# A change to a kernel

A Trainium2 kernel in raw Bass. Each change is traced through the code before it is run; then its result is given, and at the end why.

## The inputs

From the reference program:

~~~python
D_MODEL = 2048
BATCH = 1
SEQ = 256
DEPTH = 1
CTX_LEN = 256
GRID_W = 64
A_HEADS = 8
A_DK = 128
A_DV = 128
A_WIDTH = A_HEADS * A_DK
B_WIDTH = 1024
CONV_W = 3
D_FF = 5632
CHUNK = 64
EPS = 1e-6
REC_COLS = 4 * A_WIDTH
IN_COLS = REC_COLS + A_WIDTH + 3 * B_WIDTH + 2 * D_MODEL
N_META = 16
BLOCK_Q = 128
SB_HEADS = 8
SB_HEAD_DIM = 128
SB_WIDTH = SB_HEADS * SB_HEAD_DIM
DIFF_HEADS = 8
DIFF_QK_DIM = 64
DIFF_V_DIM = 2 * DIFF_QK_DIM
DIFF_QK_WIDTH = DIFF_HEADS * 2 * DIFF_QK_DIM
DIFF_WIDTH = DIFF_HEADS * DIFF_V_DIM
MIX_WIDTH = SB_WIDTH + DIFF_WIDTH
IN_SIZES = (SB_WIDTH, SB_WIDTH, SB_WIDTH, SB_WIDTH,
            DIFF_QK_WIDTH, DIFF_QK_WIDTH, DIFF_WIDTH, DIFF_WIDTH)
IN_WIDTH = 4 * SB_WIDTH + 2 * DIFF_QK_WIDTH + 2 * DIFF_WIDTH
ROPE_THETA = 500000.0
ROT_DIM = DIFF_QK_DIM // 4
RMS_EPS = 1e-6
SUBLN_EPS = 1e-5
_drawn_inputs = setup_inputs
def setup_inputs(seed=0):
    out = dict(first_inputs(seed))
    for name, value in second_inputs(seed + 1).items():
        if name != "x":
            out[name + "_2"] = value
    return out
def setup_inputs(seed=0):
    import zlib
    import numpy as np
    out = dict(_drawn_inputs(seed))
    spreads = {}
    factors = {'ctx': 8.0,
     'c_ctx': 8.0,
     'norm1_g': 6.082,
     'lb_raw': 8.0,
     'a_norm_g': 8.0,
     'norm2_g': 8.0,
     'ffn_db': 8.0,
     'norm_w_2': 3.953,
     'q_norm_w_2': 8.0,
     'k_norm_w_2': 7.693,
     'lambda_q1_2': 4.045,
     'lambda_k1_2': 2.941,
     'subln_w_2': 8.0}
    for name, (base, spread) in spreads.items():
        noise = np.random.default_rng([zlib.crc32(name.encode()), seed]).standard_normal(out[name].shape)
        drawn = base * np.exp(spread * noise) if base else spread * noise
        out[name] = __import__('jax').numpy.asarray(drawn.astype(out[name].dtype))
    for name, factor in factors.items():
        out[name] = (out[name] * factor).astype(out[name].dtype)
    return out
~~~

## The kernel

This version passes the check below. Parts that the changes do not touch are left out, as marked.

~~~python
from contextlib import ExitStack
import numpy as np
import concourse.bass as bass
from concourse import mybir
F32 = mybir.dt.float32
F32R = mybir.dt.float32r
ACT = mybir.ActivationFunctionType
ALU = mybir.AluOpType
AX = mybir.AxisListType
P = 128
D = 2048
KD = D // P
T = 256
HEADS = 8
FF = 5632 // P
NMETA = 16
TA = T + NMETA
GRID = 64
EPS = 1e-6
SUBLN_EPS = 1e-5
LAM_INIT = 0.8 - 0.6
LEVELS = 8
TINY = 2.0 ** -64
NEG = -1e30
DT = 11
DH = 6
PHASES = [
    ("mod1", 8, "mmmm"),
    ("rec", 8, "ssss"),
    ("mix", 8, "smsmsmsm"),
    ("merge", 8, "sssmsssm"),
    ("out", 8, "smsm"),
    ("up", 22, "ssss"),
    ("down", 8, "ssssssss"),
    ("attn", 8, "ssssssss"),
    ("proj", 4, "ssss"),
]
UNIT0, SPLIT0 = {}, {}
_u = _s = 0
for _n, _it, _k in PHASES:
    UNIT0[_n], SPLIT0[_n] = _u, _s
    _u += _it * len(_k)
    _s += _it * _k.count("s")
ITERS = {n: it for n, it, _ in PHASES}
KINDS = {n: k for n, _, k in PHASES}
VCOLS = {}
# ... lines 47 to 52 left out
NVEC = _o
CCOLS = {}
# ... lines 55 to 66 left out
CHAIN = {"v_mod1": 6, "v_rec": 6, "v_mix": 36, "v_merge": 2, "v_up": 16, "v_attn": 26, "a_mix": 3, "a_attn": 4,
         "v_out": 15, "p_mix": 12, "p_merge": 6, "p_out": 3}
class Chain:
    def __init__(self, eng, sem):
        self.eng, self.sem, self.base, self.n, self.start = eng, sem, 0, 0, 0
    def enter(self, i, per):
        self.per, self.n, self.start = per, 0, self.base + i * per
    def leave(self, iters, name):
        assert self.n == self.per, f"CHAIN {name} {self.n}"
        self.base += iters * self.per
        self.n, self.start = 0, self.base
    def link(self, ins):
        self.n += 1
        ins.then_inc(self.sem, 1)
        self.eng.wait_ge(self.sem, self.start + self.n)
    def mark(self, ins):
        self.n += 1
        ins.then_inc(self.sem, 1)
    def wait(self):
        self.eng.wait_ge(self.sem, self.start + self.n)
    def wait_but_last(self):
        self.eng.wait_ge(self.sem, self.start + self.n - 1)
    def straight(self):
        self.base = self.base + self.n
        self.n, self.start = 0, self.base
def build(nc, xct, metat, vec, con1, con2, wts, wdown, park, outt):
    ctx = ExitStack()
    with ctx:
        base = 16512
        def at(name, kb, shape, dt=F32):
            return nc.alloc_sbuf_tensor_at(name, shape, dt, offset=base + int(kb * 1024))
        def sem(name):
            return ctx.enter_context(nc.semaphore(name))
        RAW = at("raw", 0, [P, 4, 16, P])
        HI = at("hi", 32, [P, 2, 16, P], F32R)
        LO = at("lo", 48, [P, 2, 16, P], F32R)
        HX = at("hx", 64, [P, 4, KD, T], F32R)
        YAB = at("yab", 96, [P, 4, HEADS, T], F32R)
        XC = at("xc", 128, [P, 2, KD, T])
# ... lines 106 to 110 left out
        ROW = at("row", 182, [P, 4, P])
        FG = at("fg", 144, [P, 2, HEADS, T])
        VT = at("vt", 160, [P, 2, HEADS * P])
        ST = at("st", 168, [P, 2, HEADS, P])
        QF = at("qf", 176, [P, HEADS, T])
        MRG = at("mrg", 144, [P, 2, KD, T], F32R)
        X1 = at("x1", 128, [P, KD, T])
        SH = at("sh", 96, [P, FF, T], F32R)
        SL = at("sl", 140, [P, FF, T], F32R)
        XF = at("xf", 64, [P, KD, T])
        U2 = at("u2", 96, [P, 2, KD, TA], F32R)
        MIX = at("mix", 130, [P, 2, 2 * HEADS, T], F32R)
# ... lines 123 to 125 left out
        VEC = at("vec", cbase, [P, NVEC])
        MODV = at("modv", cbase + 2.75, [P, 6 * KD, 2])
        AM1 = at("am1", cbase + 3.5, [P, KD, 2])
        AM2 = at("am2", cbase + 3.625, [P, KD])
        LBV = at("lbv", cbase + 3.6875, [P, 3, 16])
        CS = at("cs", cbase + 3.875, [P, KD, 2])
        ONESR = at("onesr", cbase + 4.0, [P, P])
        SMALL = at("small", cbase + 4.5, [P, 32])
        SG = at("sg", 128, [P, 2, 2, T])
        FC = at("fc", 132, [P, 2, T])
        LC = at("lc", 134, [P, 2, T])
        EXC = at("exc", 136, [P, 2, T])
        KDT = at("kdt", 138, [P, 4, P])
        VS = at("vs", 140, [P, 2, T])
        VCT = at("vct", 142, [P, 2, P])
        SGQ = at("sgq", 143, [P, T])
        ONE = at("one", 184, [P, T])
        AR = at("ar", 128, [P, 4, T])
# ... lines 144 to 146 left out
        QL = at("ql", 139, [P, 2, 2, T])
        KS = at("ks", 143, [P, T])
        TT1 = at("tt1", 184, [P, 3, P])
        SCT = at("sct", 185.5, [P, 2, 4, P])
        SC = at("sc", 189.5, [P, 2, T])
        QS = at("qs", 191.5, [P, 2, T])
        GS = at("gs", 193.5, [P, T])
        SGG = at("sgg", 194.5, [P, T])
        UP = at("up", 195.5, [P, T + 8])
        ON = at("on", 185.5, [P, 2, P])
        OSQ = at("osq", 186.5, [P, 2, P])
        YT = at("yt", 187.5, [P, T])
        SCB = at("scb", cbase + 4.625, [P, T])
        GA = at("ga", 184, [P, T])
        GB = at("gb", 185, [P, T])
# ... lines 162 to 164 left out
        ZERO = at("zero", 196.25, [P, T])
        RS2 = at("rs2", 187, [P, T])
        N2 = at("n2", 188, [P, 8, T])
        AT = at("at", 184, [P, 6, GRID + 2])
        CV = at("cv", 185.75, [P, T])
# ... lines 170 to 172 left out
        RSF = at("rsf", 190, [P, T])
        MSF = at("msf", 191, [P, T])
        METT = at("mett", 80, [P, KD, NMETA])
        RS3 = at("rs3", 81, [P, TA])
        SQM = at("sqm", 82.0625, [P, KD, NMETA])
        N3 = at("n3", 84.1875, [P, 4, TA])
        a0 = 80
        DQK = at("dqk", a0, [P, 2, TA])
        DN = at("dn", a0 + 2.125, [P, 2, TA])
        DR = at("dr", a0 + 4.25, [P, 2, TA])
        DV = at("dv", a0 + 6.375, [P, TA])
        DVT = at("dvt", a0 + 7.4375, [P, 3, P])
        SV = at("sv", a0 + 8.9375, [P, TA])
        SVT = at("svt", a0 + 10, [P, 3, P])
        SQF = at("sqf", a0 + 11.5, [P, T])
        SKF = at("skf", a0 + 12.5, [P, TA])
        GSB = at("gsb", a0 + 13.5625, [P, T])
        GDF = at("gdf", a0 + 14.5625, [P, T])
        b0 = 162 + NC2 / 256
        SS = at("ss", b0, [P, 2, P + NMETA + TA])
        WTS = at("wts", b0 + 3.25, [P, 3 * P])
        WTM = at("wtm", b0 + 4.75, [P, T])
        ZS = at("zs", b0 + 5.75, [P, 3 * P])
        ZM = at("zm", b0 + 7.25, [P, T])
        LZ = at("lz", b0 + 8.25, [P, 3 * P])
        LM = at("lm", b0 + 9.75, [P, T])
        AZ = at("az", b0 + 10.75, [P, 3 * P])
        AM = at("am", b0 + 12.25, [P, T])
        MT = at("mt", b0 + 13.25, [P, T])
        OD = at("od", b0 + 14.25, [P, T])
        RSD = at("rsd", b0 + 15.25, [P, T])
        SGA = at("sga", b0 + 16.25, [P, T])
        ONEP = at("onep", b0 + 17.25, [P, P])
        ON128 = at("on128", b0 + 17.75, [P, P])
        ATS = at("ats", b0 + 18.25, [P, 24])
        OUTS = at("outs", 80, [P, KD, T])
        ACC = ctx.enter_context(nc.psum_tensor("acc", [P, 4, 512], F32))
        AUX = ctx.enter_context(nc.psum_tensor("aux", [P, 4, 512], F32))
        raw_full = [sem(f"raw_full{i}") for i in range(4)]
        hi_half, lo_half = sem("hi_half"), sem("lo_half")
        mm_half = sem("mm_half")
        bank_free = sem("bank_free")
        v_chain, a_chain = sem("v_chain"), sem("a_chain")
        in_vec, in_con, in_x, in_con2, in_meta = (sem(n) for n in ("in_vec", "in_con", "in_x", "in_con2", "in_meta"))
        c_sig, c_silu, ones_set = sem("c_sig"), sem("c_silu"), sem("ones_set")
        mod_sum, p_chain = sem("mod_sum"), sem("p_chain")
        mod_sum_v = sem("mod_sum_v")
        col_mm = sem("col_mm")
        lb_exp, lb_max = sem("lb_exp"), sem("lb_max")
        sq1_done, sq1_read, ss1_mm, rs1_done = sem("sq1_done"), sem("sq1_read"), sem("ss1_mm"), sem("rs1_done")
        n1_ready, h1_aff, hx_ready = sem("n1_ready"), sem("h1_aff"), sem("hx_ready")
        gate_sig = sem("gate_sig")
        ctx_f, ctx_ln, ctx_scan, ctx_exp, kd_ready = (sem(n) for n in ("ctx_f", "ctx_ln", "ctx_scan", "ctx_exp", "kd_ready"))
        kd_tr, kdt_ready, v_tr, vt_ready, s_mm, s_ready = (
            sem(n) for n in ("kd_tr", "kdt_ready", "v_tr", "vt_ready", "s_mm", "s_ready"))
        f_ready, f_ln, lv_sum, lv_exp, lv_mul, ks_ready = (
            sem(n) for n in ("f_ready", "f_ln", "lv_sum", "lv_exp", "lv_mul", "ks_ready"))
        sc_mm, sc_read, o_mm, o_rstd, on_ready, on_tr, ya_ready = (
            sem(n) for n in ("sc_mm", "sc_read", "o_mm", "o_rstd", "on_ready", "on_tr", "ya_ready"))
        yb_ready, mrg_ready = sem("yb_ready"), sem("mrg_ready")
# ... lines 233 to 250 left out
        def vc(name, j=0, n=1):
            o = VCOLS[name][0] + j
            return VEC[:, o:o + n]
        def vcd(name, j):
            return VEC[:, bass.ds(VCOLS[name][0] + j, 1)]
        def c1(name):
            o, w = CCOLS[name]
            return CON1[:, o:o + w]
        def c2(name):
            o, w = C2COLS[name]
            return CON2[:, o:o + w]
        def unit(ph, i, p):
            L = len(KINDS[ph])
            return UNIT0[ph] + i * L + p, UNIT0[ph] // 4 + i * (L // 4) + p // 4
        def split(ph, i, p):
            k = KINDS[ph]
            n = (k + "s")[:p].count("s")
            return SPLIT0[ph] + i * k.count("s") + n, n % 2
        def slot_distance(ph, p):
            return {"mix": 3, "out": 3, "merge": (3, 3, 2)[p % 4] if p % 4 < 3 else 0}.get(ph, 2)
        def halves(ph):
            return ((0, DH), (DH, DT)) if ph == "down" else ((0, 8), (8, 16))
        block = ctx.enter_context(nc.Block())
        @block.sync
        def _(sp):
            def load(ph, i, p, first=False):
                u, u4 = unit(ph, i, p)
                back = {"mix": {0: 2, 2: 2, 4: 2, 6: 2}, "merge": {0: 2, 2: 3, 4: 3, 5: 3, 6: 3}, "out": {0: 2, 2: 2}}.get(ph, {})
                if p in back:
                    s = split(ph, i, p)[0]
                    sp.wait_ge(lo_half, 2 * (s - back[p]) + 2)
                elif not first:
                    sp.wait_ge(mm_half, 2 * (u - 3))
                if ph == "down":
                    src = wdown[bass.ds(u - UNIT0[ph], 1)].rearrange("a p t n -> (a p) t n")
                    sp.dma_start(RAW[:, p % 4, 0:DT, :], src).then_inc(raw_full[p % 4], 16)
                else:
                    w = u if UNIT0[ph] < UNIT0["down"] else u - 64
                    src = wts[bass.ds(w, 1)].rearrange("a p t n -> (a p) t n")
                    sp.dma_start(RAW[:, p % 4, :, :], src).then_inc(raw_full[p % 4], 16)
            sp.dma_start(VEC[:], vec).then_inc(in_vec, 16)
            sp.dma_start(CON1[:], con1).then_inc(in_con, 16)
            for p in range(4):
                load("mod1", 0, p, True)
            sp.dma_start(XC[:], xct.rearrange("s (k p) t -> p s k t", p=P)).then_inc(in_x, 16)
            with sp.Fori(1, ITERS["mod1"]) as i:
                for p in range(4):
                    load("mod1", i, p)
            for ph, iters, kinds in PHASES[1:4]:
                with sp.Fori(0, iters) as i:
                    for p in range(len(kinds)):
                        load(ph, i, p)
            sp.wait_ge(ya_ready, 1 + HEADS)
            sp.dma_start(X1[:], xct[0].rearrange("(k p) t -> p k t", p=P)).then_inc(in_x1, 16)
            with sp.Fori(0, ITERS["out"]) as i:
                for p in range(4):
                    load("out", i, p)
            with sp.Fori(0, ITERS["up"]) as i:
                for p in range(4):
                    load("up", i, p)
            with sp.Fori(0, ITERS["down"]) as i:
                for p in range(8):
                    load("down", i, p)
            with sp.Fori(0, ITERS["attn"]) as i:
                for p in range(8):
                    load("attn", i, p)
            with sp.Fori(0, ITERS["proj"]) as i:
                for p in range(4):
                    load("proj", i, p)
        def pool_units(ph, i):
            if ph == "mix":
                return [(p, 4 * i + p // 2) for p in (1, 3, 5, 7)]
            if ph == "merge":
                return [(p, 4 * HEADS + 2 * i + p // 4) for p in (3, 7)]
            return [(1, 4 * HEADS + KD + i)]
        @block.gpsimd
        def _(pool):
            ch = Chain(pool, p_chain)
            pool.wait_ge(c_silu, 1)
            for ph in ("mix", "merge", "out"):
                with pool.Fori(0, ITERS[ph]) as i:
                    ch.enter(i, CHAIN["p_" + ph])
                    for p, _ in pool_units(ph, i):
                        pool.wait_ge(raw_full[p % 4], 16 * (unit(ph, i, p)[1] + 1))
                        w = RAW[:, p % 4]
                        ch.link(nc.gpsimd.tensor_tensor(w, w, CS[:, :, 0].unsqueeze(2).broadcast_to([P, KD, P]), ALU.mult))
                        for n in (8, 4, 2):
                            ins = nc.gpsimd.tensor_tensor(w[:, 0:n, :], w[:, 0:n, :], w[:, n:2 * n, :], ALU.add)
                            if n > 2:
                                ch.link(ins)
                        ins.then_inc(mod_sum, 1)
                ch.leave(ITERS[ph], "p_" + ph)
            pool.wait_ge(bank_free, UNIT0["up"])
            pool.dma_start(park, X1[:]).then_inc(x1_out, 16)
            pool.wait_ge(x1_out, 16)
            pool.wait_ge(mm_half, 2 * UNIT0["down"])
            pool.dma_start(XF[:], park).then_inc(in_x1b, 16)
            pool.dma_start(METT[:], metat.rearrange("(k p) t -> p k t", p=P)).then_inc(in_meta, 16)
            pool.wait_ge(mm_half, 2 * UNIT0["attn"])
            pool.dma_start(CON2[:], con2).then_inc(in_con2, 16)
            with pool.Fori(0, ITERS["proj"]) as i:
                for p in range(4):
                    pool.wait_ge(bank_free, unit("proj", i, p)[0] + 1)
                    dst = outt[bass.ds(4 * i + p, 1)].rearrange("a p t -> (a p) t")
                    pool.dma_start(dst, OUTS[:, bass.ds(4 * i + p, 1), :].rearrange("p a t -> p (a t)")).then_inc(out_done, 16)
            pool.wait_ge(x1_out, 16)
            pool.wait_ge(out_done, 16 * KD)
        @block.scalar
        def _(act):
            A = nc.scalar
            for one in (kdt_ready, s_ready, lv_exp, h1_aff, cv_sig, sq2_done, sq3_done):
                act.sem_inc(one, 1)
            ch = Chain(act, a_chain)
            def hi(ph, i, p):
                L = len(KINDS[ph])
                if p < L and KINDS[ph][p] == "m":
                    return
                u, u4 = unit(ph, i, p)
                s, slot = split(ph, i, p)
                act.wait_ge(raw_full[p % 4], 16 * (u4 + 1))
                for h, (a, b) in enumerate(halves(ph) if p < L else ((0, 8), (8, 16))):
                    need = 2 if ph == "down" and p == L else h + 1
                    act.wait_ge(mm_half, 2 * (u - slot_distance(ph, p)) + need)
                    A.activation(HI[:, slot, a:b, :], RAW[:, p % 4, a:b, :], ACT.Copy).then_inc(hi_half, 1)
            def done(ph, i, p):
                act.wait_ge(mm_half, 2 * unit(ph, i, p)[0] + 2)
            act.wait_ge(in_vec, 16)
            A.activation(CS[:], VEC[:, VCOLS["c"][0]:VCOLS["c"][0] + 2 * KD].rearrange("p (k s) -> p k s", s=2),
                         ACT.Sigmoid).then_inc(c_sig, 1)
            act.wait_ge(lb_max, 1)
            A.activation(LBV[:, 0:2, :], LBV[:, 0:2, :], ACT.Exp).then_inc(lb_exp, 1)
            act.wait_ge(in_x, 16)
            for g in range(4):
                if g >= 2:
                    act.wait_ge(sq1_read, g - 1)
                for s in range(2):
                    ins = A.activation(SQ1[:, g % 2, :, s, :], XC[:, s, 4 * g:4 * g + 4, :], ACT.Square)
                ins.then_inc(sq1_done, 1)
            act.wait_ge(ss1_mm, 1)
            act.wait_ge(ones_set, 1)
            ch.link(A.activation(RS1[:].rearrange("p s t -> p (s t)"), AUX[:, 0, :], ACT.Ln, bias=SMALL[:, 0:1]))
            A.activation(RS1[:], RS1[:], ACT.Exp, scale=-0.5).then_inc(rs1_done, 1)
            ch.straight()
            with act.Fori(0, ITERS["mod1"]) as i:
                for p in (0, 1):
                    j = 2 * i + p
# ... lines 397 to 401 left out
                    ins.then_inc(h1_aff, 1)
            hi("rec", 0, 0)
            with act.Fori(0, ITERS["rec"]) as i:
                for d in (0, 1):
                    hi("rec", i, d + 1)
                    done("rec", i, d)
                    act.wait_ge(bank_free, unit("rec", i, d)[0] - 3)
                    A.activation(SG[:, d].rearrange("p s t -> p (s t)"), ACC[:, d, :], ACT.Sigmoid).then_inc(gate_sig, 1)
                hi("rec", i, 3)
                act.wait_ge(ctx_f, i + 1)
                A.activation(LC[:], LC[:], ACT.Ln).then_inc(ctx_ln, 1)
# ... lines 413 to 415 left out
                A.activation(KDT[:].rearrange("p a b -> p (a b)"), AUX[:, 0, :], ACT.Copy).then_inc(kdt_ready, 1)
                hi("rec", i, 4)
                done("rec", i, 3)
                act.wait_ge(bank_free, unit("rec", i, 0)[0])
                A.activation(SGQ[:], ACC[:, 3, 0:T], ACT.Sigmoid).then_inc(gate_sig, 1)
                act.wait_ge(s_mm, 1 + i + 1)
                A.activation(ST[:, :, bass.ds(i, 1), :].rearrange("p s a d -> p s (a d)"),
                             AUX[:, 2, 0:2 * P].rearrange("p (s d) -> p s d", s=2), ACT.Copy).then_inc(s_ready, 1)
            GSIG = 3 * HEADS
            def mix_norm(i):
                act.wait_ge(o_mm, 1 + i + 1)
                for t in range(2):
                    ins = A.activation(OSQ[:, t, :], AUX[:, 3, t * P:(t + 1) * P], ACT.Square,
                                       accum_out=SMALL[:, 4 + t:5 + t])
                ch.link(ins)
                ch.link(A.activation(SMALL[:, 6:8], SMALL[:, 4:6], ACT.Ln, scale=1.0 / P, bias=SMALL[:, 0:1]))
                ch.link(A.activation(SMALL[:, 8:10], SMALL[:, 6:8], ACT.Exp, scale=-0.5))
                A.activation(SMALL[:, 10:12], SMALL[:, 8:10], ACT.Copy).then_inc(o_rstd, 1)
            def mix_head(i, peeled):
                def level(l):
                    h = 1 << l
                    act.wait_ge(lv_sum, 9 * i + l + 1)
                    act.wait_ge(sc_mm, 1 + 9 * i + (l if l >= 2 else 0))
                    q = QL[:, l % 2].rearrange("p a (n two h) -> p a n two h", two=2, h=h)
                    r = AR[:].rearrange("p a (n two h) -> p a n two h", two=2, h=h)
                    for side, src in ((1, 0), (0, 2)):
                        ins = A.activation(q[:, :, :, side, :], r[:, src:src + 2, :, side, :], ACT.Exp)
                    ins.then_inc(lv_exp, 1)
                act.wait_ge(f_ready, i + 1)
# ... lines 445 to 448 left out
                level(1)
                if not peeled:
                    mix_norm(i - 1)
                level(2)
# ... lines 453 to 505 left out
            with act.Fori(0, ITERS["up"]) as i:
                for jj in range(2):
# ... lines 508 to 518 left out
                    A.activation(S1[:], CV[:], ACT.Silu).then_inc(cv_sig, 1)
            with act.Fori(0, ITERS["down"]) as i:
                for jj in range(2):
                    for q in range(4):
                        hi("down", i, 4 * jj + q + 1)
                    act.wait_ge(bank_free, unit("down", i, 4 * jj + 3)[0] + 1)
                    act.wait_ge(ss3_mm, 1 + 2 * i + jj)
                    x = XF[:, bass.ds(2 * i + jj, 1), :].rearrange("p a t -> p (a t)")
# ... lines 527 to 541 left out
            GSIG = GSIG + HEADS + 2 * KD
            with act.Fori(0, ITERS["attn"]) as i:
# ... lines 544 to 556 left out
                for c in range(2):
                    for t, (a, b) in enumerate(((0, P + NMETA), (P + NMETA, P + NMETA + TA))):
                        ins = A.activation(SS[:, c, a:b], SS[:, c, a:b], ACT.Exp,
                                           bias=ATS[:, 2 * t + c:2 * t + c + 1],
# ... lines 561 to 590 left out
        def _(pe):
            for one in (kd_tr, v_tr, s_mm, sc_mm, o_mm, ss2_mm, ss3_mm, d_sc, dv_tr, d_av, b_z, bv_tr, b_av):
                pe.sem_inc(one, 1)
            def mm(*a, **k):
                return pe.matmul(*a, **k)
            def mod_rest(ph, i, p):
                u = unit(ph, i, p)[0]
                if (ph, p) == ("out", 3):
                    pe.wait_ge(mod_sum_v, i + 1)
                else:
                    pe.wait_ge(mod_sum, dict(pool_units(ph, i))[p] + 1)
                pe.wait_ge(bank_free, u - 3)
                for k in range(2):
                    ins = mm(ACC[:, p % 4, 0:1], RAW[:, p % 4, k, :], SMALL[:, 3:4], start=k == 0, stop=k == 1)
                ins.then_inc(mm_half, 2)
            def prod(ph, i, p, xh, xl, out, groups=None, bank_wait=None, between=None,
                     inputs=None):
                u, _ = unit(ph, i, p)
                s, slot = split(ph, i, p)
                if bank_wait is None:
                    pe.wait_ge(bank_free, u - 3)
                elif bank_wait is not False:
                    pe.wait_ge(bank_free, bank_wait)
                n = halves(ph)[1][1]
                for h, (a, b) in enumerate(halves(ph)):
                    if h and between:
                        between()
                    pe.wait_ge(lo_half, 2 * s + h + 1)
                    for k in range(a, b):
                        if inputs and k % 4 == 0:
                            pe.wait_ge(inputs, k // 4 + 1)
                        first, last = groups(k) if groups else (k == 0, k == n - 1)
                        o = out(k)
                        mm(o, HI[:, slot, k, :], xh(k), start=first, stop=False)
                        mm(o, HI[:, slot, k, :], xl(k), start=False, stop=False)
                        ins = mm(o, LO[:, slot, k, :], xh(k), start=False, stop=last)
                    ins.then_inc(mm_half, 1)
            def turn(i, p):
                pe.wait_ge(bank_free, unit("mod1", i, p)[0] + 1)
                mm(AUX[:, (p + 1) % 4, 0:2], ROW[0:2, p, :], c1("ident")[0:2, 0:2], start=True, stop=True).then_inc(col_mm, 1)
            def rows(i, p, first=False):
                u, u4 = unit("mod1", i, p)
                pe.wait_ge(raw_full[p], 16 * (u4 + 1))
                if not first:
                    pe.wait_ge(bank_free, u - 3)
                for k in range(KD):
                    ins = mm(ACC[0:2, p, 0:P], CS[:, k, :], RAW[:, p, k, :], start=k == 0, stop=k == KD - 1)
                ins.then_inc(mm_half, 2)
            pe.wait_ge(c_silu, 1)
            for p in range(4):
                rows(0, p, True)
            pe.wait_ge(in_con, 16)
            for p in range(3):
                turn(0, p)
            rows(1, 0)
            rows(1, 1)
            pe.wait_ge(sq1_read, 4)
            mm(AUX[:, 0, :], ONESR[:], SS1[:].rearrange("p s t -> p (s t)"), start=True, stop=True).then_inc(ss1_mm, 1)
            rows(1, 2)
            pe.wait_ge(rs1_done, 1)
            turn(0, 3)
            turn(1, 0)
            turn(1, 1)
            rows(1, 3)
            turn(1, 2)
            turn(1, 3)
            with pe.Fori(2, ITERS["mod1"]) as i:
                for p in range(4):
                    rows(i, p)
# ... lines 660 to 662 left out
            pe.wait_ge(hx_ready, KD)
            with pe.Fori(0, ITERS["rec"]) as i:
                xch, xcl = (lambda k: HX[:, 0:3:2, k, :]), (lambda k: HX[:, 1:4:2, k, :])
                for p in range(3):
                    prod("rec", i, p, xch, xcl, lambda k: ACC[:, p, :].rearrange("p (s t) -> p s t", s=2))
                def turns():
                    pe.wait_ge(kd_ready, i + 1)
# ... lines 670 to 673 left out
                    ins.then_inc(kd_tr, 1)
                    pe.wait_ge(bank_free, unit("rec", i, 2)[0] + 1)
                    pe.wait_ge(vt_ready, 1 + i)
                    for s in range(2):
                        for t in range(2):
                            ins = pe.transpose(AUX[:, 1, (2 * s + t) * P:(2 * s + t + 1) * P], VS[:, s, t * P:(t + 1) * P], c1("ident"))
                    ins.then_inc(v_tr, 1)
                prod("rec", i, 3, lambda k: HX[:, 0, k, :], lambda k: HX[:, 1, k, :], lambda k: ACC[:, 3, 0:T],
                     between=turns)
                pe.wait_ge(kdt_ready, 1 + i + 1)
# ... lines 684 to 690 left out
            def mix_cross(i):
                pe.wait_ge(lv_mul, 9 * i + 8)
                pe.wait_ge(ya_ready, 1 + i)
                mm(AUX[:, 2, 0:P], QL[:, 1, 1, 0:P], QL[:, 1, 0, P:T], start=True, stop=True)
                mm(AUX[:, 2, P:T], QL[:, 1, 1, P:T], QL[:, 1, 0, 0:P], start=True, stop=True).then_inc(sc_mm, 1)
            def mix_outputs(i):
                pe.wait_ge(sc_read, 1 + 3 * i + 3)
                pe.wait_ge(lv_mul, 9 * i + 9)
                for t in range(2):
                    o = AUX[:, 3, t * P:(t + 1) * P]
                    for s in range(2):
                        mm(o, SC[:, s, t * P:(t + 1) * P], VT[:, s, bass.ds(i * P, P)], start=s == 0, stop=False)
                    for d in range(2):
                        ins = mm(o, QS[:, d, t * P:(t + 1) * P], ST[:, d, bass.ds(i, 1), :].rearrange("p a d -> p (a d)"),
                                 start=False, stop=d == 1)
                ins.then_inc(o_mm, 1)
            def mix_turn(i):
                pe.wait_ge(on_ready, i + 1)
                for t in range(2):
                    ins = pe.transpose(AUX[:, 2, T + t * P:T + (t + 1) * P], ON[:, t, :], c1("ident"))
                ins.then_inc(on_tr, 1)
            def mix_head(i, peeled):
                xh, xl = (lambda k: HX[:, 0, k, :]), (lambda k: HX[:, 1, k, :])
                def tiles(slot, q, k):
                    for t in range(2):
                        ins = mm(AUX[:, t, slot * P:(slot + 1) * P], k[:, t * P:(t + 1) * P], q[:, t * P:(t + 1) * P],
                                 start=True, stop=True)
                    ins.then_inc(sc_mm, 1)
                def level(l):
                    pe.wait_ge(lv_mul, 9 * i + l + 1)
                    if l == 3:
                        pe.wait_ge(sc_read, 1 + 3 * i + 1)
                    tiles((l + 1) % 4, QL[:, l % 2, 0, :], QL[:, l % 2, 1, :])
                def between(l):
                    return lambda: level(l)
                prod("mix", i, 0, xh, xl, lambda k: ACC[:, 0, 0:T], between=None if peeled else lambda: mix_cross(i - 1))
                if not peeled:
                    mix_outputs(i - 1)
                pe.wait_ge(ks_ready, i + 1)
# ... lines 730 to 733 left out
                prod("mix", i, 2, xh, xl, lambda k: ACC[:, 2, 0:T], between=between(1))
                if not peeled:
                    mix_turn(i - 1)
                level(2)
# ... lines 738 to 766 left out
                def squares(n):
                    pe.wait_ge(sq2_done, 1 + 2 * i + n + 1)
                    mm(AUX[:, 0, 0:T], ONESR[:], SQ2[:, n % 2, :], start=False, stop=False).then_inc(ss2_mm, 1)
# ... lines 770 to 775 left out
            with pe.Fori(0, ITERS["up"]) as i:
                for p in range(4):
                    prod("up", i, p, lambda k: HX[:, 0, k, :], lambda k: HX[:, 1, k, :], lambda k: ACC[:, p, 0:T],
                         inputs=hx2_ready if p == 0 else None)
            pe.wait_ge(bank_free, UNIT0["down"] - 3)
            for n in range(2):
                mm(AUX[:, n, 0:T], ONESR[:], ZERO[:], start=True, stop=False)
            with pe.Fori(0, ITERS["down"]) as i:
                def squares(n):
                    pe.wait_ge(zero_set, 2)
                    pe.wait_ge(sq3_done, 1 + 2 * i + n + 1)
                    for m in range(2):
                        ins = mm(AUX[:, m, 0:T], ONESR[:], SQ3[:, n % 2, m, :], start=False, stop=False)
                    ins.then_inc(ss3_mm, 1)
                for jj in range(2):
                    for q in range(4):
                        p = 4 * jj + q
                        u = unit("down", i, p)[0]
                        if jj == 0:
                            pe.wait_ge(s_hidden, 1 + DT * (q + 1))
                        prod("down", i, p, lambda k: SH[:, DT * q + k, :], lambda k: SL[:, DT * q + k, :],
                             lambda k: ACC[:, jj, 0:T], lambda k: (q == 0 and k == 0, q == 3 and k == DT - 1),
                             bank_wait=u - 4 if q == 0 else False,
                             between=(lambda: squares(jj - 1)) if q == 1 else None)
            pe.wait_ge(sq3_done, 1 + KD)
            for m in range(2):
# ... lines 802 to 813 left out
            with pe.Fori(0, ITERS["attn"]) as i:
                def proj(p, meta, between=None, inputs=None):
                    a = 0 if meta else NMETA
                    prod("attn", i, p, lambda k: U2[:, 0, k, a:TA], lambda k: U2[:, 1, k, a:TA],
                         lambda k: ACC[:, p % 4, 0:TA - a], between=between, inputs=inputs)
                def tokens_major(src, bank):
                    for n, (a, w) in enumerate(((NMETA, P), (NMETA + P, P), (0, NMETA))):
                        ins = pe.transpose(AUX[0:w, bank, n * P:(n + 1) * P], src[:, a:a + w], c1("ident"))
                    return ins
                proj(0, False, inputs=u2_ready)
# ... lines 824 to 848 left out
                def turns():
                    pe.wait_ge(d_w, i + 1)
                    q1 = P + NMETA
                    for n, a in enumerate((NMETA, q1 + NMETA, q1 + NMETA + P)):
                        pe.transpose(AUX[:, 3, n * P:(n + 1) * P], SS[:, 0, a:a + P], c1("ident"))
                    for n, a in enumerate((0, q1)):
                        ins = pe.transpose(AUX[0:NMETA, 0, n * P:(n + 1) * P], SS[:, 0, a:a + NMETA], c1("ident"))
                    ins.then_inc(d_wtr, 1)
# ... lines 857 to 884 left out
        def _(dve):
            V = nc.vector
# ... lines 887 to 890 left out
            def lo(ph, i, p, only=(0, 1)):
                L = len(KINDS[ph])
                if p < L and KINDS[ph][p] == "m":
                    return
                s, slot = split(ph, i, p)
                for h in only:
                    a, b = (halves(ph) if p < L else ((0, 8), (8, 16)))[h]
                    dve.wait_ge(hi_half, 2 * s + h + 1)
                    V.tensor_tensor(LO[:, slot, a:b, :], RAW[:, p % 4, a:b, :], HI[:, slot, a:b, :].bitcast(F32),
                                    ALU.subtract).then_inc(lo_half, 1)
            def done(ph, i, p):
                dve.wait_ge(mm_half, 2 * unit(ph, i, p)[0] + 2)
            def modv(ph, i, p, idx):
                done(ph, i, p)
                V.tensor_scalar(MODV[:, bass.ds(idx, 1), 0:1].rearrange("p a b -> p (a b)"), ACC[:, p % 4, 0:1],
                                vcd("bmod", idx), None, ALU.add).then_inc(bank_free, 1)
            def split_small(dst_hi, dst_lo, src, ready=None):
                link(V.tensor_copy(dst_hi, src))
                ins = V.tensor_tensor(dst_lo, src, dst_hi.bitcast(F32), ALU.subtract)
                return ins
# ... lines 911 to 929 left out
            def rows(i, p):
                done("mod1", i, p)
                V.tensor_copy(ROW[0:2, p, :], ACC[0:2, p, 0:P]).then_inc(bank_free, 1)
            def mod1(i, peeled):
                for b in range(2):
                    j = 2 * i + b
                    for p in () if peeled else ((0, 1, 2), (3,))[b]:
                        rows(i, p)
                    dve.wait_ge(col_mm, 4 * i + 2 * b + 1)
# ... lines 939 to 956 left out
            for g in range(4):
                dve.wait_ge(sq1_done, g + 1)
                q = SQ1[:, g % 2]
                link(V.tensor_tensor(q[:, 0:2], q[:, 0:2], q[:, 2:4], ALU.add))
                ins = V.tensor_tensor(SS1[:] if g == 0 else q[:, 0], q[:, 0], q[:, 1], ALU.add)
                if g > 0:
                    link(ins)
                    ins = V.tensor_tensor(SS1[:], SS1[:], q[:, 0], ALU.add)
                ins.then_inc(sq1_read, 1)
                dve.wait_ge(sq1_read, g + 1)
            mod1(0, True)
            ch.straight()
            with dve.Fori(1, ITERS["mod1"]) as i:
                ch.enter(i - 1, CHAIN["v_mod1"])
                mod1(i, False)
            ch.leave(ITERS["mod1"] - 1, "v_mod1")
            lo("rec", 0, 0)
            with dve.Fori(0, ITERS["rec"]) as i:
                ch.enter(i, CHAIN["v_rec"])
                def head(t, d):
                    return t[:, d, bass.ds(i, 1), :].rearrange("p a t -> p (a t)")
                def gate(d):
                    dve.wait_ge(gate_sig, 3 * i + d + 1)
                    l0 = LBV[:, 0, bass.ds(HEADS * d + i, 1)]
                    l1 = LBV[:, 1, bass.ds(HEADS * d + i, 1)]
                    mark(V.tensor_scalar(head(FG, d), SG[:, d, 0, :], l1, l0, ALU.mult, ALU.add))
                    V.tensor_scalar(FC[:, d, :], SG[:, d, 1, :], l1, l0, ALU.mult, ALU.add).then_inc(bank_free, 1)
                lo("rec", i, 1)
                gate(0)
                lo("rec", i, 2)
                gate(1)
                ch.wait()
                dve.wait_ge(bank_free, unit("rec", i, 1)[0] + 1)
                link(V.tensor_scalar(LC[:], FC[:], TINY, None, ALU.max))
                V.tensor_scalar(FC[:], FC[:], -1.0, 1.0, ALU.mult, ALU.add).then_inc(ctx_f, 1)
                lo("rec", i, 3)
                dve.wait_ge(ctx_ln, i + 1)
                dve.wait_ge(kd_tr, 1 + i)
# ... lines 995 to 998 left out
                V.tensor_tensor_scan(EXC[:, 1, 1:T], ONE[:, 0:T - 1], LC[:, 1, 0:T - 1], 0.0,
                                     ALU.mult, ALU.add).then_inc(ctx_scan, 1)
                done("rec", i, 2)
                dve.wait_ge(v_tr, 1 + i)
                V.tensor_copy(VS[:].rearrange("p s t -> p (s t)"), ACC[:, 2, :]).then_inc(bank_free, 1)
# ... lines 1004 to 1009 left out
                V.tensor_copy(VT[:, :, bass.ds(i * P, P)], AUX[:, 1, 0:T].rearrange("p (t d) -> p t d", t=2)).then_inc(vt_ready, 1)
                lo("rec", i, 4)
                dve.wait_ge(gate_sig, 3 * i + 3)
                V.tensor_tensor(QF[:, bass.ds(i, 1), :].rearrange("p a t -> p (a t)"), ACC[:, 3, 0:T], SGQ[:],
                                ALU.mult).then_inc(bank_free, 1)
            ch.leave(ITERS["rec"], "v_rec")
            GSIG = 3 * HEADS
            link(V.memset(UP[:], 0.0))
            ch.straight()
            dve.wait_ge(vt_ready, 1 + HEADS)
            dve.wait_ge(s_mm, 1 + HEADS)
            dve.wait_ge(bank_free, UNIT0["mix"])
            def mix_on(i):
                dve.wait_ge(o_rstd, i + 1)
                mark(V.tensor_scalar(ON[:, 0, :], AUX[:, 3, 0:P], SMALL[:, 10:11], None, ALU.mult))
                V.tensor_scalar(ON[:, 1, :], AUX[:, 3, P:T], SMALL[:, 11:12], None, ALU.mult).then_inc(on_ready, 1)
            def mix_ya(i):
                x = lambda d: YAB[:, d, bass.ds(i, 1), :].rearrange("p a t -> p (a t)")
                dve.wait_ge(on_tr, i + 1)
                link(V.scalar_tensor_tensor(YT[:], AUX[:, 2, T:2 * T], vc("anorm"), GS[:], ALU.mult, ALU.mult))
                split_small(x(0), x(1), YT[:]).then_inc(ya_ready, 1)
            def mix_head(i, peeled):
                def totals(l, n):
                    return (TT0, TT1)[l % 2][:, :, 0:n]
                def level(l):
# ... lines 1035 to 1037 left out
                    q = QL[:, l % 2].rearrange("p a (n two h) -> p a n two h", two=2, h=h)
                    for side, src in ((1, QK1), (0, QK0)):
                        o = src[:].rearrange("p a (n two h) -> p a n two h", two=2, h=h)
                        ins = V.tensor_tensor(q[:, :, :, side, :], q[:, :, :, side, :], o[:, :, :, side, :], ALU.mult)
                    ins.then_inc(lv_mul, 1)
# ... lines 1043 to 1052 left out
                def mask(g, out):
                    dve.wait_ge(sc_mm, 1 + 9 * i + 4 * g + 4)
                    m = c1("masks")[:, 4 * g * P:4 * (g + 1) * P].unsqueeze(1).broadcast_to([P, 2, 4 * P])
                    V.tensor_tensor(SCT[:].rearrange("p t s n -> p t (s n)"), AUX[:, 0:2, :], m, ALU.mult).then_inc(sc_read, 1)
                    dve.wait_ge(sc_read, 1 + 3 * i + g + 1)
                    for t in range(2):
                        ins = V.tensor_reduce(out(t), SCT[:, t].rearrange("p s n -> p n s"), AX.X, ALU.add)
                        mark(ins)
                    ch.wait()
# ... lines 1062 to 1080 left out
                level(1)
                if not peeled:
                    mix_on(i - 1)
                level(2)
                lo("mix", i, 4)
                if not peeled:
                    mix_ya(i - 1)
                    dve.wait_ge(ya_ready, 1 + i)
# ... lines 1089 to 1144 left out
                    dve.wait_ge(gate_sig, GSIG + 2 * j + 2)
                    V.tensor_tensor(M1[:], ACC[:, 2, 0:T], GA[:], ALU.mult).then_inc(bank_free, 1)
                    V.tensor_tensor(M2[:], ACC[:, 2, T:2 * T], GB[:], ALU.mult).then_inc(bank_free, 1)
                    dve.wait_ge(bank_free, unit("merge", i, p + 2)[0])
                    V.tensor_tensor(M1[:], M1[:], M2[:], ALU.add).then_inc(bank_free, 1)
                    dve.wait_ge(bank_free, unit("merge", i, p + 2)[0] + 1)
                    o = lambda s: MRG[:, s, bass.ds(j, 1), :].rearrange("p a t -> p (a t)")
                    link(V.tensor_copy(o(0), M1[:]))
                    V.tensor_tensor(o(1), M1[:], o(0).bitcast(F32), ALU.subtract).then_inc(mrg_ready, 1)
                    modv("merge", i, p + 3, 32 + j)
            ch.leave(ITERS["merge"], "v_merge")
            GSIG += 2 * KD
            dve.wait_ge(mrg_ready, KD)
            V.memset(SQ2[:, 1, :], 0.0)
            V.memset(ZERO[:], 0.0).then_inc(zero_set, 1)
            dve.wait_ge(in_x1, 16)
            with dve.Fori(0, ITERS["out"]) as i:
                ch.enter(i, CHAIN["v_out"])
                for jj in range(2):
                    j = 2 * i + jj
                    if jj == 1:
                        dve.wait_ge(raw_full[3], 16 * (unit("out", i, 3)[1] + 1))
                        w = RAW[:, 3]
                        for k in range(KD):
                            if k >= 2:
                                ch.wait_but_last()
                            if k < 2:
                                ins = V.tensor_scalar(w[:, k, :], w[:, k, :], CS[:, k, 0:1], None, ALU.mult)
                            else:
                                ins = V.scalar_tensor_tensor(w[:, k % 2, :], w[:, k, :], CS[:, k, 0:1], w[:, k % 2, :],
                                                             ALU.mult, ALU.add)
                            if k < KD - 1:
                                mark(ins)
                        ins.then_inc(mod_sum_v, 1)
                    lo("out", i, 2 * jj + 2)
                    done("out", i, 2 * jj)
                    x1 = X1[:, bass.ds(j, 1), :].rearrange("p a t -> p (a t)")
                    g1 = MODV[:, bass.ds(32 + j, 1), 0:1].rearrange("p a b -> p (a b)")
                    V.scalar_tensor_tensor(x1, ACC[:, 2 * jj, 0:T], g1, x1, ALU.mult, ALU.add).then_inc(bank_free, 1)
                    modv("out", i, 2 * jj + 1, 80 + j)
            ch.leave(ITERS["out"], "v_out")
            dve.wait_ge(bank_free, UNIT0["up"])
            link(V.scalar_tensor_tensor(AM2[:], MODV[:, 64:80, 0], 1.0, vc("norm2", 0, KD), ALU.add, ALU.mult))
            dve.wait_ge(rs2_done, 1)
# ... lines 1189 to 1200 left out
            with dve.Fori(0, ITERS["up"]) as i:
                ch.enter(i, CHAIN["v_up"])
                for jj in range(2):
                    j = 2 * i + jj
                    def tap(r, c):
                        return AT[:, r:r + 4, c:c + GRID], vcd("dw", FF * (3 * r + c) + j)
# ... lines 1207 to 1212 left out
                    V.tensor_scalar(acc4[0], a, w, None, ALU.mult).then_inc(bank_free, 1)
                    for n, rc in enumerate(taps[1:], 1):
                        a, w = tap(*rc)
                        if n == 4:
                            lo("up", i, 2 * jj + 2, (0,))
                        if n == 2:
                            dve.wait_ge(bank_free, unit("up", i, 2 * jj)[0] + 1)
                        elif n > 2:
                            ch.wait_but_last()
                        mark(V.scalar_tensor_tensor(acc4[n % 2], a, w, acc4[n % 2], ALU.mult, ALU.add))
# ... lines 1223 to 1235 left out
            dve.wait_ge(in_x1b, 16)
            with dve.Fori(0, ITERS["down"]) as i:
                for jj in range(2):
                    j = 2 * i + jj
                    for q in range(4):
                        lo("down", i, 4 * jj + q + 1)
                    done("down", i, 4 * jj + 3)
                    xf = XF[:, bass.ds(j, 1), :].rearrange("p a t -> p (a t)")
                    g2 = MODV[:, bass.ds(80 + j, 1), 0:1].rearrange("p a b -> p (a b)")
                    V.scalar_tensor_tensor(xf, ACC[:, jj, 0:T], g2, xf, ALU.mult, ALU.add).then_inc(bank_free, 4)
            dve.wait_ge(bank_free, UNIT0["attn"])
            V.memset(ONEP[:], 1.0)
            V.memset(ON128[:], 1.0 / P).then_inc(at_const, 1)
# ... lines 1249 to 1275 left out
            with dve.Fori(0, ITERS["attn"]) as i:
                ch.enter(i, CHAIN["v_attn"])
                def take(p, dst, n):
                    done("attn", i, p)
                    V.tensor_copy(dst, ACC[:, p % 4, 0:n]).then_inc(bank_free, 1)
                def mixed(g):
                    o = lambda s: MIX[:, s, bass.ds(HEADS * g + i, 1), :].rearrange("p a t -> p (a t)")
                    split_small(o(0), o(1), MT[:]).then_inc(mix_ready, 1)
# ... lines 1284 to 1327 left out
                ch.wait()
                for t, r in enumerate((slice(0, q1), slice(q1, q1 + TA))):
                    mark(V.tensor_scalar(SS[:, 1, r], SS[:, 1, r], ATS[:, 16 + t:17 + t], None, ALU.mult))
                ch.wait()
                for t, r in enumerate((slice(0, q1), slice(q1, q1 + TA))):
                    ins = V.scalar_tensor_tensor(SS[:, 0, r], SS[:, 0, r], ATS[:, 8 + 2 * t:9 + 2 * t], SS[:, 1, r],
                                                 ALU.mult, ALU.subtract)
# ... lines 1335 to 1370 left out
            def put(i, p):
                done("proj", i, p)
                V.tensor_tensor(OUTS[:, bass.ds(4 * i + p, 1), :].rearrange("p a t -> p (a t)"), ACC[:, p, 0:T], XF[:, bass.ds(4 * i + p, 1), :].rearrange("p a t -> p (a t)"),
                                ALU.add).then_inc(bank_free, 1)
# ... lines 1375 to 1408 left out
def kernel(**inputs):
# ... lines 1410 to 1413 left out
    def blocks(v):
        return np.ascontiguousarray(v.reshape(-1, P).T)
    def units(w):
        k, n = w.shape
        return w.reshape(k // P, P, n // P, P).transpose(2, 1, 0, 3)
# ... lines 1419 to 1439 left out
    wts = np.stack(order)
# ... lines 1441 to 1444 left out
    vec = np.concatenate([
# ... lines 1446 to 1448 left out
        blocks(np.tile(g["q_norm_w_2"][0], 2)), blocks(np.tile(g["k_norm_w_2"][0], 2)), blocks(g["subln_w_2"][0]),
# ... lines 1450 to 1456 left out
    args = [nc.dram_tensor(n, a.shape, F32, kind="ExternalInput").ap() for n, a in arrays.items()]
    args.append(nc.dram_tensor("park", (P, KD, T), F32, kind="Internal").ap())
    args.append(nc.dram_tensor("outt", (KD, P, T), F32, kind="ExternalOutput").ap())
# ... lines 1460 to 1463 left out
~~~

## The check

Each version is built for the chip and then run in the instruction-level simulator with its race detector on. The run must end, and the outputs must be finite and agree with the reference within bounds. A version can fail by a data race, a semaphore race, a deadlock, NaN or inf, wrong values, a read of memory that it has not written, or a refusal by the build. The simulator fills memory that was never written with NaN and refuses most reads of bytes that still belong to an earlier tile. The race detector takes semaphore waits and drains, with what follows from them, as order. Queue order serves between TensorE's matmuls and transposes, except in the row-tile case below; on another engine it does not order a compute instruction's write after an earlier compute instruction's read, whatever the distance. It also counts as data races, when nothing orders them, two engines on one PSUM bank and 32-partition quadrant, reads included; two matmuls from different row tiles of one tiling mode into one bank and quadrant; and two Pool instructions in which different Q7 cores both read or both write the same 16 partitions, the cores being counted from each operand's start partition. A wait on an engine's compute instruction covers its earlier compute instructions. Most reads of SBUF or PSUM bytes last written under another tensor's name are refused, padding included.

## Change 1, to the kernel above

~~~diff
--- before.py
+++ after.py
@@ -208,7 +208,7 @@
         OUTS = at("outs", 80, [P, KD, T])
         ACC = ctx.enter_context(nc.psum_tensor("acc", [P, 4, 512], F32))
         AUX = ctx.enter_context(nc.psum_tensor("aux", [P, 4, 512], F32))
-        raw_full = [sem(f"raw_full{i}") for i in range(4)]
+        raw_full = [[sem(f"raw_full{i}_{h}") for h in range(2)] for i in range(4)]
         hi_half, lo_half = sem("hi_half"), sem("lo_half")
         mm_half = sem("mm_half")
         bank_free = sem("bank_free")
@@ -276,18 +276,18 @@
             def load(ph, i, p, first=False):
                 u, u4 = unit(ph, i, p)
                 back = {"mix": {0: 2, 2: 2, 4: 2, 6: 2}, "merge": {0: 2, 2: 3, 4: 3, 5: 3, 6: 3}, "out": {0: 2, 2: 2}}.get(ph, {})
-                if p in back:
-                    s = split(ph, i, p)[0]
-                    sp.wait_ge(lo_half, 2 * (s - back[p]) + 2)
-                elif not first:
-                    sp.wait_ge(mm_half, 2 * (u - 3))
-                if ph == "down":
-                    src = wdown[bass.ds(u - UNIT0[ph], 1)].rearrange("a p t n -> (a p) t n")
-                    sp.dma_start(RAW[:, p % 4, 0:DT, :], src).then_inc(raw_full[p % 4], 16)
-                else:
-                    w = u if UNIT0[ph] < UNIT0["down"] else u - 64
-                    src = wts[bass.ds(w, 1)].rearrange("a p t n -> (a p) t n")
-                    sp.dma_start(RAW[:, p % 4, :, :], src).then_inc(raw_full[p % 4], 16)
+                for h, (a, b) in enumerate(halves(ph)):
+                    if p in back:
+                        s = split(ph, i, p)[0]
+                        sp.wait_ge(lo_half, 2 * (s - back[p]) + 2)
+                    elif not first:
+                        sp.wait_ge(mm_half, 2 * (u - 3) - 1 + h if ph not in ("mod1", "rec", "down", "attn") else 2 * (u - 3))
+                    if ph == "down":
+                        src = wdown[bass.ds(u - UNIT0[ph], 1)].rearrange("a p t n -> (a p) t n")
+                    else:
+                        w = u if UNIT0[ph] < UNIT0["down"] else u - 64
+                        src = wts[bass.ds(w, 1)].rearrange("a p t n -> (a p) t n")
+                    sp.dma_start(RAW[:, p % 4, a:b, :], src[:, a:b, :]).then_inc(raw_full[p % 4][h], 16)
             sp.dma_start(VEC[:], vec).then_inc(in_vec, 16)
             sp.dma_start(CON1[:], con1).then_inc(in_con, 16)
             for p in range(4):
@@ -331,7 +331,8 @@
                 with pool.Fori(0, ITERS[ph]) as i:
                     ch.enter(i, CHAIN["p_" + ph])
                     for p, _ in pool_units(ph, i):
-                        pool.wait_ge(raw_full[p % 4], 16 * (unit(ph, i, p)[1] + 1))
+                        pool.wait_ge(raw_full[p % 4][0], 16 * (unit(ph, i, p)[1] + 1))
+                        pool.wait_ge(raw_full[p % 4][1], 16 * (unit(ph, i, p)[1] + 1))
                         w = RAW[:, p % 4]
                         ch.link(nc.gpsimd.tensor_tensor(w, w, CS[:, :, 0].unsqueeze(2).broadcast_to([P, KD, P]), ALU.mult))
                         for n in (8, 4, 2):
@@ -367,8 +368,10 @@
                     return
                 u, u4 = unit(ph, i, p)
                 s, slot = split(ph, i, p)
-                act.wait_ge(raw_full[p % 4], 16 * (u4 + 1))
                 for h, (a, b) in enumerate(halves(ph) if p < L else ((0, 8), (8, 16))):
+                    act.wait_ge(raw_full[p % 4][h], 16 * (u4 + 1))
+                    if p == L and h == 0:
+                        act.wait_ge(raw_full[p % 4][1], 16 * (u4 + 1))
                     need = 2 if ph == "down" and p == L else h + 1
                     act.wait_ge(mm_half, 2 * (u - slot_distance(ph, p)) + need)
                     A.activation(HI[:, slot, a:b, :], RAW[:, p % 4, a:b, :], ACT.Copy).then_inc(hi_half, 1)
@@ -630,10 +633,11 @@
                 mm(AUX[:, (p + 1) % 4, 0:2], ROW[0:2, p, :], c1("ident")[0:2, 0:2], start=True, stop=True).then_inc(col_mm, 1)
             def rows(i, p, first=False):
                 u, u4 = unit("mod1", i, p)
-                pe.wait_ge(raw_full[p], 16 * (u4 + 1))
                 if not first:
                     pe.wait_ge(bank_free, u - 3)
                 for k in range(KD):
+                    if k % 8 == 0:
+                        pe.wait_ge(raw_full[p][k // 8], 16 * (u4 + 1))
                     ins = mm(ACC[0:2, p, 0:P], CS[:, k, :], RAW[:, p, k, :], start=k == 0, stop=k == KD - 1)
                 ins.then_inc(mm_half, 2)
             pe.wait_ge(c_silu, 1)
@@ -1163,7 +1167,8 @@
                 for jj in range(2):
                     j = 2 * i + jj
                     if jj == 1:
-                        dve.wait_ge(raw_full[3], 16 * (unit("out", i, 3)[1] + 1))
+                        dve.wait_ge(raw_full[3][0], 16 * (unit("out", i, 3)[1] + 1))
+                        dve.wait_ge(raw_full[3][1], 16 * (unit("out", i, 3)[1] + 1))
                         w = RAW[:, 3]
                         for k in range(KD):
                             if k >= 2:
~~~

### Trace

1. The diff, hunk by hunk.
- `raw_full` becomes four pairs of semaphores, one per slot and half: eight names for four.
- `load` issues two DMAs per unit, `RAW[:, p % 4, a:b, :]` from `src[:, a:b, :]`. In mix, merge, out, up and proj the `mm_half` wait becomes `2 * (u - 3) - 1 + h`; elsewhere it stays `2 * (u - 3)`. The `lo_half` waits keep their values.
- Pool waits for both halves.
- `hi` on ACT waits per half, with both needed first when `p == L`.
- PE `rows` waits at `k % 8 == 0`.
- The DVE block of out unit 3 waits for both halves.
- No tensor, PSUM bank or shape is added.

2. Is every use of `raw_full` converted? The printed users are `load`, the Pool loop, `hi`, `rows` and the DVE block at `jj == 1`; all now index `[p][h]`. The left-out lines cannot be checked, and nothing printed points to another user. Semaphores grow by four against the 256 on the core, of which some are reserved; the printed list is below that.

3. Counts. Each half DMA adds 16 once per use of a slot. For rec, i=0, p=0: u=32, u4=8, so the wait is 16*9=144. Slot 0 has had eight mod1 loads and one rec load by then, which is 144 on each half. For proj i=3: units total 32+32+64+64+32+88+64+64+16=456, so there are 114 loads per slot and the last wait is 1824. Both semaphores of a slot count alike, since `load` runs both halves in every phase.

4. Can two DMAs in flight share one semaphore? The Trainium skill warns that increments of two such DMAs mix before the full count. The next DMA on `raw_full[p][h]` is the load of unit u+4. It waits for `mm_half` or `lo_half`, which follow from a consumer that waited for that half's full 16. Half 0 at the early threshold rests on `prod` half 0, hence `lo_half` 2s+1, `hi_half` 2s+1, and `raw_full[p][0]`. No mixing arises.

5. Is `2 * (u - 3) - 1` enough for overwriting rows 0:8? Slot u%4 last held unit u-4, and `mm_half` stands at 2(u-4)=2(u-3)-2 before that unit. A split unit adds one per half, so h=0 waits for the first half and h=1 for the second. For up i=0, p=0: u=224, and the waits are 441 and 442. Unit 220 is out(7,0), whose `prod` halves bring 441 then 442. Its first half waited for `lo_half` 2s+1, so DVE had read `RAW[:, 0, 0:8]`, and ACT before it through `hi_half`. The matmuls themselves read HI and LO, not RAW. The half-0 write is ordered after every reader of those rows.

6. What if unit u-4 is an "m" unit? Then `mod_rest` adds 2 in one step, from 2(u-3)-2 to 2(u-3). The odd threshold is therefore met only after the whole unit. For up i=0, p=1, u-4 is out(7,1): Pool's chained adds end in `mod_sum`, PE waits for it, reads `RAW[:, p % 4, k, :]` for k=0,1, then increments. For p=3 the DVE chain ends in `mod_sum_v`. All writers come before the count. `mm_half` is raised by PE alone, and PE matmuls complete in program order by the Trainium skill, so a single producer meets the wait.

7. Is PE order equal to unit order where lines are left out (mix, merge)? The unchanged waits in `done`, at `2 * unit + 2`, already require it, and `slot_distance` (3,3,2 in merge) matches it. Merge p=1 at i=0 follows mix(7,5), an m unit; for i>0 it follows merge(i-1,5), a split unit with halves 0:8 and 8:16. Both cases are settled by steps 5 and 6.

8. Do the half borders agree between successive occupants? A mismatch would matter only around down, with (0,6),(6,11). Down and attn loads keep the full wait `2 * (u - 3)`, as do mod1 and rec. Proj i=0 follows attn(7,4..7), whose halves are 0:8 and 8:16 and whose `prod` uses the same `halves`. Every phase with the early wait thus follows a unit split at 8, or an m unit.

9. The `back` waits. Mix p=4 waits for `lo_half` 2(s-2)+2. Split indices go p0,p2,p4,p6, so s-2 is mix p0 of the same i, which is unit u-4. Merge p=5 has split index 4 and s-3=1, which is p1, unit u-4. Both halves of `lo` are then finished, and ACT's reads came before them, so either new DMA is safe.

10. Does `hi` read a half not yet landed? For `p < L`, rows a:b equal the DMA's halves, down's 0:6 and 6:11 included. At `p == L` ACT uses 0:8 and 8:16 although the next unit may be a down unit with borders at 6. Rows 6 and 7 then belong to DMA half 1. The lines `if p == L and h == 0: act.wait_ge(raw_full[p % 4][1], ...)` cover that. Rows 11:16 there were written under RAW by up or earlier loads, so they hold finite data. `lo` follows `hi_half`, which closes the DVE side.

11. `rows`: k=0..7 needs half 0 and k=8 waits for half 1 before that matmul is issued. Its `bank_free` wait now comes earlier than the raw waits; the conditions are the same. Pool and DVE wait for both before touching all sixteen rows.

12. Deadlock? SP's second wait equals or is below the old one, and the first is weaker. ACT's h=0 wait is weaker than before, and its half-1 wait needs only DMA half 1 of unit u, which needs `mm_half` 2(u-3) or an earlier `lo_half`. ACT issued `hi` for unit u-4 earlier on its queue, and the old code demanded that DMA before h=0 anyway. Mod1's first loads skip the wait through `first`. No new cycle appears.

13. Operands. `src` is [128,16,128], or [128,11,128] for down; slicing dim 1 leaves partitions on dim 0 with contiguous rows, so 128 partitions give k=16 engines. Both DMAs come from SP. The slices stay within bounds. `halves` is defined before the sync block.

14. Weighing: no fault was found. The riskiest new access is the early half-0 write to `RAW[:, p % 4, 0:8, :]` in mix, merge, out, up and proj. It is closed by `pe.wait_ge(lo_half, 2 * s + h + 1)` before the matmuls that raise `mm_half`. The second risk, rows 6 and 7 at down's wrap, is closed by the extra wait at `p == L`. The forecast is a pass, with left-out lines as the remaining doubt.

Verdict before the run: it passes the check (chance of passing: 87 in 100).

### Result

The version passed the check. It also gave the right result on a Trainium2 chip.

## Why change 1 passed

A near version failed with a data race:

~~~text
RaceCondition: Single-core race (core 0)
READ(raw_49) without proper synchronization with prior op WRITE(raw_49) that updates raw_full0_1 to 1264, but this READ only waited on raw_full0_1 >= 1248. The prior op is SDMA packets on HWDGE queue of SP (qSPDynamicHW) engines 0,1,2,3,4,5,6,7,8,9,10,11,12,13,14,15 (#629 on engine 0).
Prior Instruction I-857 :  SP DMACopy out=[dt.float32@raw_49_set+768:[[8192, 128], [1, 640]], R64[SP_bcreg0_lo:SP_bcreg0_hi]] in=[dt.float32@wdown_set:R[SP_tmp_855][[1408, 128], [1, 640]], R64[SP_bcreg0_lo:SP_bcreg0_hi]] queue=qSPDynamicHW mode=Copy oob_is_err=True cce_op=AluOpType.bypass single_packet=False ant_dge_precooked=True  update:S[raw_full0_1]+=16
[cut]
~~~

From that version to this one:

~~~diff
--- before.py
+++ after.py
@@ -282,5 +282,5 @@
                         sp.wait_ge(lo_half, 2 * (s - back[p]) + 2)
                     elif not first:
-                        sp.wait_ge(mm_half, 2 * (u - 3) - 1 + h if ph not in ("mod1", "rec", "down") else 2 * (u - 3))
+                        sp.wait_ge(mm_half, 2 * (u - 3) - 1 + h if ph not in ("mod1", "rec", "down", "attn") else 2 * (u - 3))
                     if ph == "down":
                         src = wdown[bass.ds(u - UNIT0[ph], 1)].rearrange("a p t n -> (a p) t n")
@@ -371,5 +371,5 @@
                 for h, (a, b) in enumerate(halves(ph) if p < L else ((0, 8), (8, 16))):
                     act.wait_ge(raw_full[p % 4][h], 16 * (u4 + 1))
-                    if ph == "down" and p == L and h == 0:
+                    if p == L and h == 0:
                         act.wait_ge(raw_full[p % 4][1], 16 * (u4 + 1))
                     need = 2 if ph == "down" and p == L else h + 1
~~~

Each load is now two DMAs with their own semaphores, so the split can break wherever a reader's half differs from the DMA's half. That happens at `p == L`: `hi` takes `(0, 8), (8, 16)`, while a down unit arrives as `((0, DH), (DH, DT))`, rows 0:6 and 6:11. Reading rows 0:8 therefore touches both DMAs. The line that keeps it right is `if p == L and h == 0:` with its wait on `raw_full[p % 4][1]`.

The near version made that wait only when `ph == "down"`. Down starts at unit 312, so its first slot-0 load is the 79th and raises each half to 16*79 = 1264. The message's write starts at element 768 = 6*128 and runs 640 = 5*128 elements: rows 6:11. The read had seen only 1248 = 16*78, the count of slot 0's last up load.

The message does not print the reader. It is likely ACT's first-half copy in `hi("up", 21, 4)`, which awaited only half 0; that call is left out, but the matching `lo("up", i, 2 * jj + 2, (0,))` is printed. Dropping the `ph` test covers it. The deciding rule comes from code and message: a wait on half 0's semaphore says nothing of the later half-1 DMA. The Trainium skill agrees that completion semaphores are what order DMAs.

The trace in hindsight. Step 10 decided it: it found that rows 6 and 7 belong to DMA half 1 and named the wait that covers them. Step 14 places that risk only "at down's wrap"; the near run's count of 1264 puts its failure at the entry to down, at the end of up, which step 10's "the next unit may be a down unit" does include.

Step 12 is false in "ACT's h=0 wait is weaker than before": at `p == L` both halves are awaited first, as strong as the old single wait. Its "the first is weaker" holds only for the `mm_half` waits of mix, merge, out, up and proj; in mod1, rec, down, attn and at the `back` entries the first wait is unchanged. Its "ACT issued `hi` for unit u-4 earlier" fails where unit u-4 is an m unit, as for up i=0, p=1, since `hi` makes no copy there. Its finding of no cycle stands.

The recounted 144, 456, 114, 1824, 441 and 442 hold. Steps 2 and 7 rested partly on left-out lines; the pass settles them for the simulator, and the correct chip run is a separate result.

To carry over. When one load is split into several DMAs with separate semaphores, compare each reader's row range with each DMA's range at every phase change, including the prefetch of the next phase's first unit. A reader whose range spans two DMAs must be ordered after both.
